# A change to a kernel

A Trainium2 kernel in raw Bass. Each change is traced through the code before it is run; then its result is given, and at the end why.

## The inputs

From the reference program:

~~~python
D_MODEL = 2048
BATCH = 1
SEQ = 256
DEPTH = 2
D_MIX = D_MODEL
GLA_HEADS = 6
GLA_DK = 64
GLA_DV = 128
GLA_GATE_RANK = 16
GLA_GATE_TEMP = 16.0
GLA_CHUNK = 64
GLA_WIDTH = GLA_HEADS * GLA_DV
MLA_HEADS = 6
MLA_Q_LORA = 384
MLA_KV_LORA = 256
MLA_NOPE = 128
MLA_ROPE = 64
MLA_DV = 128
MLA_WIDTH = MLA_HEADS * MLA_DV
ROPE_THETA = 10000.0
Q_BLOCK = 128
CONV_CH = D_MIX - GLA_WIDTH - MLA_WIDTH
CONV_K = 3
EPS = 1e-6
IN_SPLIT_SIZES = (
    GLA_HEADS * GLA_DK,
    GLA_HEADS * GLA_DK,
    GLA_WIDTH,
    2 * GLA_GATE_RANK,
    MLA_Q_LORA,
    MLA_KV_LORA,
    MLA_ROPE,
    CONV_CH,
    CONV_CH,
    CONV_CH,
    D_MIX,
)
IN_DIM = sum(IN_SPLIT_SIZES)
kernel_name = "bidir_hybrid_gla_mla_shortconv_adaln"
_drawn_inputs = setup_inputs
def setup_inputs(seed: int = 0) -> dict:
    key = jax.random.key(seed)
    ks = jax.random.split(key, 24)
    f32 = jnp.float32
    def nrm(k, shape, std):
        return std * jax.random.normal(k, shape, f32)
    def gain(k, shape):
        return 1.0 + 0.1 * jax.random.normal(k, shape, f32)
    L = DEPTH
    offsets = jax.random.randint(ks[2], (BATCH, 1), 0, 1024, dtype=jnp.int32)
    positions = offsets + jnp.arange(SEQ, dtype=jnp.int32)[None, :]
    return {
        "x": nrm(ks[0], (BATCH, SEQ, D_MODEL), 1.0),
        "c": nrm(ks[1], (BATCH, D_MODEL), 1.0),
        "positions": positions,
        "ada_w": nrm(ks[3], (L, D_MODEL, 3 * D_MODEL), 0.5 * D_MODEL ** -0.5),
        "ada_b": nrm(ks[4], (L, 3 * D_MODEL), 0.02),
        "norm_g": gain(ks[5], (L, D_MODEL)),
        "w_in": nrm(ks[6], (L, D_MODEL, IN_DIM), D_MODEL ** -0.5),
        "gla_wg_f": nrm(ks[7], (L, GLA_GATE_RANK, GLA_HEADS * GLA_DK), GLA_GATE_RANK ** -0.5),
        "gla_bg_f": nrm(ks[8], (L, GLA_HEADS * GLA_DK), 0.1),
        "gla_wg_b": nrm(ks[9], (L, GLA_GATE_RANK, GLA_HEADS * GLA_DK), GLA_GATE_RANK ** -0.5),
        "gla_bg_b": nrm(ks[10], (L, GLA_HEADS * GLA_DK), 0.1),
        "gla_norm_g": gain(ks[11], (L, GLA_DV)),
        "mla_q_norm_g": gain(ks[12], (L, MLA_Q_LORA)),
        "mla_kv_norm_g": gain(ks[13], (L, MLA_KV_LORA)),
        "mla_w_uq": nrm(ks[14], (L, MLA_Q_LORA, MLA_HEADS * (MLA_NOPE + MLA_ROPE)), MLA_Q_LORA ** -0.5),
        "mla_w_ukv": nrm(ks[15], (L, MLA_KV_LORA, MLA_HEADS * (MLA_NOPE + MLA_DV)), MLA_KV_LORA ** -0.5),
        "mla_out_g": gain(ks[16], (L, MLA_WIDTH)),
        "conv_w": nrm(ks[17], (L, CONV_K, CONV_CH), CONV_K ** -0.5),
        "conv_out_g": gain(ks[18], (L, CONV_CH)),
        "w_out": nrm(ks[19], (L, D_MIX, D_MODEL), D_MIX ** -0.5),
        "final_g": gain(ks[20], (D_MODEL,)),
    }
def setup_inputs(seed=0):
    import zlib
    import numpy as np
    out = dict(_drawn_inputs(seed))
    spreads = {}
    factors = {'gla_bg_f': 8.0,
     'gla_bg_b': 8.0,
     'gla_norm_g': 3.239,
     'mla_q_norm_g': 8.0,
     'mla_kv_norm_g': 3.119,
     'mla_out_g': 3.348,
     'conv_out_g': 3.967}
    for name, (base, spread) in spreads.items():
        noise = np.random.default_rng([zlib.crc32(name.encode()), seed]).standard_normal(out[name].shape)
        drawn = base * np.exp(spread * noise) if base else spread * noise
        out[name] = __import__('jax').numpy.asarray(drawn.astype(out[name].dtype))
    for name, factor in factors.items():
        out[name] = (out[name] * factor).astype(out[name].dtype)
    return out
~~~

## The kernel

This version passes the check below. Parts that the changes do not touch are left out, as marked.

~~~python
from contextlib import ExitStack
import concourse.bass as bass
from concourse import mybir
P = 128
D = 2048
T = 256
DEPTH = 2
KT = D // P
HEADS = 6
PAIRS = HEADS // 2
DK = 64
CH = 64
NCH = T // CH
RANK = 16
QL, KVL = 384, 256
CONVT = 4
EPS = 1e-6
ROWS = 4
RING, SPLIT = 5, 2
WIDE = 512
ADA_GROUPS = 3 * D // WIDE
SM_SCALE = (128 + 64) ** -0.5
GROUPS = (
    [("latq", 512, ROWS, 4), ("latkv", 256, ROWS, 4), ("gq", 384, ROWS, 4), ("gk", 384, ROWS, 4)]
    + [(f"gv{i}", 384, ROWS, 4) for i in range(2)]
    + [(f"conv{i}", 384, ROWS, 4) for i in range(CONVT)]
    + [(f"uq{i}", 384, 3, 1) for i in range(3)]
    + [(f"kn{i}", 384, 2, 1) for i in range(2)]
    + [(f"vm{i}", 384, 2, 1) for i in range(2)]
    + [(f"z{i}", 512, ROWS, 4) for i in range(4)]
    + [(f"out{i}", 512, ROWS, 4) for i in range(4)]
)
GROUP_AT = {g[0]: n for n, g in enumerate(GROUPS)}
NG = len(GROUPS)
SIDE = 4
CHUNKS = [(n, k) for k in range(4) for n in range(SIDE)] + [
    (n, k) for n, g in enumerate(GROUPS) if n >= SIDE for k in range(g[3])]
NC = len(CHUNKS)
FIRST_CHUNK = {g: min(i for i, (n, _) in enumerate(CHUNKS) if GROUPS[n][0] == g) for g in GROUP_AT}
LAST_CHUNK = {g: max(i for i, (n, _) in enumerate(CHUNKS) if GROUPS[n][0] == g) for g in GROUP_AT}
SIZES = [P * GROUPS[n][1] * GROUPS[n][2] for n, _ in CHUNKS]
STREAM_AT = [sum(SIZES[:i]) for i in range(NC + 1)]
Y_ORDER = [0, 1, 2, 3, 12, 13, 14, 15, 4, 5, 6, 7, 8, 9, 10, 11]
C_NORM, C_ADAB, C_BGF, C_BGB, C_GLAG, C_QG, C_KVG, C_MLAG, C_CW, C_CG = (
    0, 16, 64, 67, 70, 71, 74, 76, 82, 94)
SMALL = 98
K_ONES, K_ID, K_MF, K_MB, K_SCAN, K_SEL, K_SIGN, K_FREQ, K_EPS = 0, 128, 256, 512, 768, 1024, 1025, 1026, 1027
CONST = 1028
GLA_AT = LAST_CHUNK["gv0"]
GLA_STEPS = 5
GLA_OUT = 6
GLAN_AT = GLA_AT + GLA_STEPS * (PAIRS - 1) + GLA_OUT + 1
CONVN_AT = LAST_CHUNK["conv3"] + 2
MLA_AT = LAST_CHUNK["vm1"] + 2
MLAN_AT = MLA_AT + HEADS + 3
PP_GROUPS = [g[0] for g in GROUPS if g[0] not in ("gq", "gk")]
LAT_AT = SIDE * 4
MAGIC = 1.5 * 2.0 ** 23
TWO_PI = (6.28125, 2029 / 2.0 ** 20, 6.283185307179586 - 6.28125 - 2029 / 2.0 ** 20)
def ada_plan(layer):
    first = [(0, g) for j in range(4) for g in (j, 4 + j)] if layer == 0 else []
    after = [(layer + 1, g) for g in range(8)] if layer + 1 < DEPTH else []
    return first + [(layer, g) for g in range(8, 12)] + after
def ada_before(layer, c):
    total = 4 * len(ada_plan(layer))
    if layer:
        return min(total, 4 + (total - 4) * max(c, 0) // (NC - 10))
    if c <= 16:
        return min(32, 8 + 2 * c)
    return min(total, 32 + (total - 32) * (c - 16) // (NC - 26))
def h_due(l, c):
    return l == 0 and c in (3, 7, 11)
def turns_in(l, c):
    if c == 0 or h_due(l, c - 1):
        return range(0)
    return range(ada_before(l, c - 1) // 4, ada_before(l, c) // 4)
ADA_FIRST = [0]
for _l in range(DEPTH):
    ADA_FIRST.append(ADA_FIRST[-1] + 4 * len(ada_plan(_l)))
LOADS = []
for _l in range(DEPTH):
    LOADS += [("a", ADA_FIRST[_l] + n) for n in range(ada_before(_l, 0))]
    if _l == 0:
        LOADS.append(("w", 0))
    for _c in range(NC):
        LOADS += [("w", _l * NC + _c + 1)] if _l * NC + _c + 1 < DEPTH * NC else []
        if _c + 1 < NC:
            LOADS += [("a", ADA_FIRST[_l] + n) for n in range(ada_before(_l, _c), ada_before(_l, _c + 1))]
PLACE = {key: i for i, key in enumerate(LOADS)}
def build(nc, xT, cT, posr, wstream, adastream, wg, small, finalg, const, out):
    F32, F32R, I32 = mybir.dt.float32, mybir.dt.float32r, mybir.dt.int32
    ALU, ACT, AX = mybir.AluOpType, mybir.ActivationFunctionType, mybir.AxisListType
    with ExitStack() as ctx:
        def sb(name, shape, dt=F32):
            return ctx.enter_context(nc.sbuf_tensor(name, shape, dt))
        def bank(name):
            return ctx.enter_context(nc.psum_tensor(name, [P, 512], F32))
        sems = {}
        def sem(name):
            if name not in sems:
                sems[name] = ctx.enter_context(nc.semaphore(name))
            return sems[name]
        x = sb("x", [P, KT, T])
        a_hi = sb("a_hi", [P, KT, T], F32R)
        a_lo = sb("a_lo", [P, KT, T], F32R)
        o = sb("o", [P, KT, T])
        ring = sb("ring", [P, RING, ROWS * WIDE])
        w_hi = sb("w_hi", [P, SPLIT, ROWS * WIDE], F32R)
        w_lo = sb("w_lo", [P, SPLIT, ROWS * WIDE], F32R)
        arow = sb("arow", [P, WIDE])
        acol = sb("acol", [P, DEPTH, 48])
        hscale = sb("hscale", [P, KT])
        ct = sb("ct", [P, KT])
        cz = sb("cz", [P, KT, 32])
        asum = sb("asum", [P, 4])
        kst = sb("kst", [P, CONST])
        par = sb("par", [P, DEPTH, SMALL])
        fing = sb("fing", [P, KT])
        wgs = sb("wgs", [P, DEPTH, 2 * QL])
        pos_i = sb("pos_i", [P, T], I32)
        rope_cos = sb("rope_cos", [P, T])
        rope_sin = sb("rope_sin", [P, T])
        sqx = sb("sqx", [P, 4, T])
        sqo = sb("sqo", [P, 4, T])
        rs = sb("rs", [P, 2 * T])
        rinv = sb("rinv", [P, 2 * T])
        rstd = sb("rstd", [P, T])
        tmp = sb("tmp", [P, 4, T])
        gx = tmp[:, 0:2, :].rearrange("p a b -> p (a b)")
# ... lines 130 to 163 left out
        def chunk_no(l, c):
            return l * NC + c
        def tile_of(l, name, j):
            if name in ("gq", "gk"):
                half = j + 3 * (name == "gk")
                return (ps, pt, pn)[half // 2][:, (half % 2) * T:(half % 2) * T + T]
            return gbanks(l, name)[j // 2][:, (j % 2) * T:(j % 2) * T + T]
        def opens_bank(name, j):
            return (j + 3 * (name == "gk")) % 2 == 0
        def pp_no(l, name):
            return l * len(PP_GROUPS) + PP_GROUPS.index(name)
        def gbanks(l, name):
            n = pp_no(l, name)
            return pp[2 * (n % 2)], pp[2 * (n % 2) + 1]
        def p(l, col, n=1):
            return par[:, l, col:col + n]
        ADA = [(l, g, k) for q in range(DEPTH) for l, g in ada_plan(q) for k in range(4)]
        def slot(kind, n):
            return PLACE[kind, n] % RING
        def landed(eng, kind, n):
            i = PLACE[kind, n]
            eng.wait_ge(sem(f"ring_in{i % RING}"), 16 * (i // RING + 1))
        block = ctx.enter_context(nc.Block())
        @block.sync
        def _(sp):
# ... lines 189 to 191 left out
            sp.dma_start(par[:, :, :], small).then_inc(sem("par_in"), 16)
            for i, (kind, n) in enumerate(LOADS):
                if i >= RING:
                    before, m = LOADS[i - RING]
                    if before == "a":
                        sp.wait_ge(sem("ada_used"), m + 1)
                    else:
                        sp.wait_ge(sem("lo_ready"), m + 1)
                if kind == "a":
                    l, g, k = ADA[n]
                    src, cols = adastream[l, g, k], ROWS * WIDE
                else:
                    l, c = divmod(n, NC)
                    cols = GROUPS[CHUNKS[c][0]][1] * GROUPS[CHUNKS[c][0]][2]
                    src = wstream[l, STREAM_AT[c]:STREAM_AT[c + 1]].rearrange("(p n) -> p n", p=P)
                sp.dma_start(ring[:, i % RING, 0:cols], src).then_inc(sem(f"ring_in{i % RING}"), 16)
                if i == RING - 1:
                    sp.dma_start(x[:, :, :], xT).then_inc(sem("x_in"), 16)
                    sp.dma_start(wgs[DK:P, :, :], wg).then_inc(sem("wg_in"), 16)
# ... lines 211 to 216 left out
        def _(pool):
# ... lines 218 to 220 left out
            def squares(tiles, ready, first):
                for i, t in enumerate(tiles):
                    n = first + i
                    if n >= 4:
                        pool.wait_ge(sem("osq_used"), n - 3)
                    pool.wait_ge(*ready(i))
                    pool.tensor_tensor(sqo[:, n % 4, :], o[:, t, :], o[:, t, :], ALU.mult
                                       ).then_inc(sem("osq_ready"), 1)
            def gate_z(l, i):
                for j in range(2):
# ... lines 231 to 234 left out
                    elif i == 1:
                        pool.wait_ge(sem("onorm_conv"), 4 * (l + 1))
                    else:
                        pool.wait_ge(sem("onorm_mla"), 6 * (l + 1))
                    pool.tensor_tensor(o[:, t:t + 2, :], o[:, t:t + 2, :],
                                       sz[:, j, :].rearrange("p (a b) -> p a b", a=2), ALU.mult
                                       ).then_inc(sem("y_ready"), 1)
            for l in range(DEPTH):
                for pr in range(PAIRS):
                    m = PAIRS * l + pr
# ... lines 245 to 256 left out
        def _(act):
            A = act.activation
            def split_hi(n):
                g, _ = CHUNKS[n % NC]
                cols = GROUPS[g][1] * GROUPS[g][2]
                landed(act, "w", n)
                if n >= SPLIT:
                    act.wait_ge(sem("chunk_done"), n - SPLIT + 1)
                A(w_hi[:, n % SPLIT, 0:cols], ring[:, slot("w", n), 0:cols], ACT.Identity
                  ).then_inc(sem("hi_ready"), 1)
            def ada_rows(m):
                act.wait_ge(sem("ada_used"), 4 * m + 4)
                if m >= 1:
                    act.wait_ge(sem("ada_turned"), m)
                A(arow[:, :], pa[:, :], ACT.Identity).then_inc(sem("arow_ready"), 1)
            def root(psum, lo, hi, width, norms_before):
                if norms_before:
                    act.wait_ge(sem("rinv_ready"), norms_before)
                A(rs[:, lo:hi], psum, ACT.Sqrt, bias=eps, scale=1.0 / width).then_inc(sem("root_ready"), 1)
            def h_hi(l, t):
                act.wait_ge(sem("hmul_ready"), 16 * l + t + 1)
                if t == 0 and l > 0:
                    act.wait_ge(sem("chunk_done"), chunk_no(l, 0))
                if t % 4 == 0:
                    act.wait_ge(sem("shift_ready"), 4 * l + t // 4 + 1)
                A(a_hi[:, t, :], tmp[:, t % 4, :], ACT.Identity, bias=acol[:, l, t:t + 1]
                  ).then_inc(sem("ahi_ready"), 1)
            def square_x(m):
                if m >= 16:
                    act.wait_ge(sem("x_ready"), m - 15)
                if m >= 4:
                    act.wait_ge(sem("xsq_used"), m - 3)
                A(sqx[:, m % 4, :], x[:, m % 16, :], ACT.Square).then_inc(sem("xsq_ready"), 1)
            def y_hi(l, part):
                act.wait_ge(sem("chunk_done"), chunk_no(l, FIRST_CHUNK["z3"] + part) + 1)
                for t in (4 * part, 4 * part + 2):
                    act.wait_ge(sem("y_ready"), 8 * l + t // 2 + 1)
                    copy(a_hi[:, t:t + 2, :], o[:, Y_ORDER[t]:Y_ORDER[t] + 2, :], "yhi_ready")
            def copy(dst, src, done):
                A(dst, src, ACT.Identity).then_inc(sem(done), 1)
            act.wait_ge(sem("c_in"), 16)
            act.wait_ge(sem("cz_zero"), 1)
            A(cz[:, :, 0], ct[:, :], ACT.Silu).then_inc(sem("cz_ready"), 1)
            ada_rows(0)
            act.wait_ge(sem("angle_ready"), 2)
            A(rope_cos[:, :], ang[:, 0:T], ACT.Sin).then_inc(sem("trig"), 1)
            A(rope_sin[:, :], ang[:, T:2 * T], ACT.Sin).then_inc(sem("trig"), 1)
            act.wait_ge(sem("x_in"), 16)
            act.wait_ge(sem("const_in"), 16)
            for m in range(16):
                square_x(m)
            act.wait_ge(sem("xsq_used"), 16)
            root(ps[:, 0:T], 0, T, D, 0)
            split_hi(0)
            for l in range(DEPTH):
                for m in range(1 if l == 0 else 0, ada_before(l, 0) // 4):
                    ada_rows(ADA_FIRST[l] // 4 + m)
                for t in range(4):
                    h_hi(l, t)
                for c, (g, k) in enumerate(CHUNKS):
                    n = chunk_no(l, c)
                    if n + 1 < DEPTH * NC:
                        split_hi(n + 1)
                    if l > 0 and c % 4 == 2 and c < 12:
                        for t in range(c + 2, c + 6):
                            h_hi(l, t)
                    name = GROUPS[g][0]
                    gn = l * NG + g
                    i = int(name[-1]) if name[-1].isdigit() else 0
                    if k == GROUPS[g][3] - 1:
                        act.wait_ge(sem("chunk_done"), n + 1)
                        if name == "latq":
                            b0, b1 = gbanks(l, name)
                            act.wait_ge(sem("rope_used"), 4 * l + 1)
                            copy(lrT[DK:P, :], b0[DK:P, 0:T], "lr_ready")
                            copy(lat[:, 0, :], b0[:, T:2 * T], "lat_ready")
                            copy(lat[:, 1:3, :], b1[:, :].rearrange("p (a b) -> p a b", a=2), "lat_ready")
                        elif name == "latkv":
                            copy(lat[:, 3:5, :], gbanks(l, name)[0][:, :].rearrange("p (a b) -> p a b", a=2),
                                 "lat_ready")
                        elif name == "gk":
                            for i in range(6):
                                copy(o[:, 2 * (i % 3) + i // 3, :], tile_of(l, ("gq", "gk")[i // 3], i % 3),
                                     "gqk_ready")
                        elif name[:2] == "uq":
                            act.wait_ge(sem("rope_used"), 4 * l + i + 2)
                            copy(o[:, 6 + 2 * i, :], tile_of(l, name, 0), "qn_ready")
                            copy(o[:, 7 + 2 * i, :], tile_of(l, name, 2), "qn_ready")
                        elif name[:2] == "kn":
                            for j in range(3):
                                copy(kn[:, 3 * i + j, :], tile_of(l, name, j), "kn_ready")
                        elif name[:2] in ("vm", "gv"):
                            dst, done = (vm, "vm_ready") if name[:2] == "vm" else (gv, "gv_ready")
                            for j in range(2):
                                copy(dst[:, j, 384 * i:384 * i + 384], gbanks(l, name)[j][:, 0:384], done)
                        elif name[:4] == "conv":
                            if i + l > 0:
                                act.wait_ge(sem("u_ready"), 4 * l + i)
                            copy(ccs[:, :], tile_of(l, name, 0), "cc_ready")
                        elif name[0] == "z":
                            for j in range(2):
                                m = 8 * l + 2 * i + j
                                if m >= 2:
                                    act.wait_ge(sem("y_ready"), m - 1)
                                A(sz[:, j, :], gbanks(l, name)[j][:, :], ACT.Silu).then_inc(sem("silu_ready"), 1)
                    if c == LAT_AT:
# ... lines 363 to 433 left out
                    if part == 2:
                        y_hi(l, 3)
                    if name[:3] == "out" and k == 3:
                        for j in range(4):
                            square_x(16 * (l + 1) + 4 * i + j)
                    if c + 1 < NC:
                        for m in range(ada_before(l, c) // 4, ada_before(l, c + 1) // 4):
                            ada_rows(ADA_FIRST[l] // 4 + m)
                    if h_due(l, c):
                        for t in range(c + 1, c + 5):
# ... lines 444 to 447 left out
        def _(pe):
            def ada_chunk(n):
                l, g, k = ADA[n]
                landed(pe, "a", n)
                if k == 0 and n >= 4:
                    pe.wait_ge(sem("ada_biased"), n // 4)
                for r in range(ROWS):
                    mm = pe.matmul(pa[32 * r:32 * r + 32, :], cz[:, ROWS * k + r, :],
                                   ring[:, slot("a", n), r * WIDE:(r + 1) * WIDE],
                                   start=(k == 0), stop=(k == 3))
                mm.then_inc(sem("ada_used"), 1)
            def ada_turn(m):
                pe.wait_ge(sem("arow_ready"), m + 1)
                for j in range(4):
                    mm = pe.transpose(pa[:, j * P:(j + 1) * P], arow[:, j * P:(j + 1) * P], ident)
                mm.then_inc(sem("ada_turned"), 1)
            def xsum(m):
                pe.wait_ge(sem("xsq_ready"), m + 1)
                mm = pe.matmul(ps[:, 0:T], ones, sqx[:, m % 4, :], start=(m % 16 == 0), stop=(m % 16 == 15))
                mm.then_inc(sem("xsq_used"), 1)
            def wait_evacuated(n):
                l, g = divmod(n, len(PP_GROUPS))
                name = PP_GROUPS[g]
                i = int(name[-1]) if name[-1].isdigit() else 0
                if name == "latq":
                    pe.wait_ge(sem("lat_ready"), 3 * l + 2)
# ... lines 474 to 485 left out
                elif name[0] == "z":
                    pe.wait_ge(sem("silu_ready"), 8 * l + 2 * i + 2)
                else:
                    pe.wait_ge(sem("x_ready"), 16 * l + 4 * i + 4)
            def weight_chunk(l, c):
                g, k = CHUNKS[c]
                name, cols, kt, nch = GROUPS[g]
                n = chunk_no(l, c)
                s = n % SPLIT
                pe.wait_ge(sem("lo_ready"), n + 1)
                if k == 0 and name in PP_GROUPS and pp_no(l, name) >= 2:
                    wait_evacuated(pp_no(l, name) - 2)
                if name[:2] in ("uq", "kn", "vm"):
                    base, mv_hi, mv_lo = 0 if name[:2] == "uq" else 3, lat_hi, lat_lo
                    pe.wait_ge(sem("latlo_ready"), 5 * (l + 1))
                else:
                    base, mv_hi, mv_lo = ROWS * k, a_hi, a_lo
                for r in range(kt):
                    if name == "latq":
                        pe.wait_ge(sem("hlo_ready"), 16 * l + base + r + 1)
                    if name == "out0":
                        pe.wait_ge(sem("ylo_ready"), 8 * l + (base + r) // 2 + 1)
                    hi_w = w_hi[:, s, r * cols:(r + 1) * cols]
                    lo_w = w_lo[:, s, r * cols:(r + 1) * cols]
                    first, last = k == 0 and r == 0, k == nch - 1 and r == kt - 1
                    if name[:2] in ("vm", "gv"):
                        for j in range(2):
                            ah = mv_hi[:, base + r, j * P:(j + 1) * P]
                            al = mv_lo[:, base + r, j * P:(j + 1) * P]
                            to = gbanks(l, name)[j][:, 0:cols]
                            pe.matmul(to, ah, hi_w, start=first, stop=False)
                            pe.matmul(to, ah, lo_w, start=False, stop=False)
                            mm = pe.matmul(to, al, hi_w, start=False, stop=last)
                    else:
                        for j in range(cols // P):
                            to = tile_of(l, name, j)
                            hi_j, lo_j = hi_w[:, j * P:(j + 1) * P], lo_w[:, j * P:(j + 1) * P]
                            ah, al = mv_hi[:, base + r, :], mv_lo[:, base + r, :]
                            pe.matmul(to, hi_j, ah, start=first and opens_bank(name, j), stop=False,
                                      skip_group_check=True)
                            pe.matmul(to, hi_j, al, start=False, stop=False, skip_group_check=True)
                            mm = pe.matmul(to, lo_j, ah, start=False, stop=last, skip_group_check=True)
                mm.then_inc(sem("chunk_done"), 1)
            def kv(bk, col, d, n, hh, pr):
                r = (n % 2) * CH
                h = 2 * pr + hh
                return pe.matmul(bk[hh * DK:(hh + 1) * DK, col * P:(col + 1) * P],
                                 keT[r:r + CH, d * 2 + n // 2, hh * DK:(hh + 1) * DK],
                                 gv[r:r + CH, n // 2, h * P:(h + 1) * P], start=True, stop=True)
            def osums(n0, count, to, first, last):
                for i in range(count):
                    pe.wait_ge(sem("osq_ready"), n0 + i + 1)
                    pe.matmul(to(i), ones, sqo[:, (n0 + i) % 4, :], start=first(i), stop=last(i)
                              ).then_inc(sem("osq_used"), 1)
            pe.wait_ge(sem("const_in"), 16)
            pe.wait_ge(sem("cz_ready"), 1)
            for l in range(DEPTH):
                for n in range(ada_before(l, 0)):
                    if l == 0 or n >= 2:
                        ada_chunk(ADA_FIRST[l] + n)
                    if n % 4 == 3:
                        ada_turn((ADA_FIRST[l] + n) // 4)
                    if l == 0 and n == 3:
                        for m in range(16):
                            xsum(m)
                        pe.wait_ge(sem("wg_in"), 16)
                for c, (g, k) in enumerate(CHUNKS):
                    name = GROUPS[g][0]
                    weight_chunk(l, c)
                    for m in turns_in(l, c):
                        ada_turn(ADA_FIRST[l] // 4 + m)
                    if c == LAT_AT:
                        pe.wait_ge(sem("gqk_ready"), 6 * (l + 1))
                        for i in range(5):
                            pe.wait_ge(sem("latsq_ready"), 5 * l + i + 1)
                            pe.matmul(pn[:, (i // 3) * T:(i // 3) * T + T], ones, sqx[:, i % 4, :],
                                      start=i in (0, 3), stop=i in (2, 4)).then_inc(sem("latsq_used"), 1)
                    h = c - MLA_AT - 2
                    if 0 <= h < HEADS:
                        pe.wait_ge(sem("probT_ready"), HEADS * l + h + 1)
                        if h > 0:
                            pe.wait_ge(sem("o_mla"), HEADS * l + h)
                        else:
                            pe.wait_ge(sem("root_ready"), 8 * l + 7)
                        for kt in range(2):
                            mm = pe.matmul(pn[:, 0:T], vm[:, kt, h * P:(h + 1) * P],
                                           probT[:, kt * T:(kt + 1) * T], start=(kt == 0), stop=(kt == 1))
                        mm.then_inc(sem("pv_done"), 1)
                    h = c - MLA_AT - 1
                    if 0 <= h < HEADS:
                        pe.wait_ge(sem("probn_ready"), 2 * (HEADS * l + h) + 2)
                        if h > 0:
                            pe.wait_ge(sem("probT_ready"), HEADS * l + h)
                        else:
                            pe.wait_ge(sem("root_ready"), 8 * l + 6)
                        for kt in range(2):
                            for q in range(2):
                                mm = pe.transpose(pt[:, kt * T + q * P:kt * T + (q + 1) * P],
                                                  prob[:, q, kt * P:(kt + 1) * P], ident)
                        mm.then_inc(sem("prob_used"), 1)
                    h = c - MLA_AT
                    if 0 <= h < HEADS:
                        if h == 0:
                            pe.wait_ge(sem("root_ready"), 8 * l + 5)
                            pe.wait_ge(sem("kr_ready"), 2 * (l + 1))
                            pe.wait_ge(sem("qr_ready"), 3 * (l + 1))
                            pe.wait_ge(sem("qn_ready"), 6 * (l + 1))
                            pe.wait_ge(sem("kn_ready"), 6 * (l + 1))
                            pe.wait_ge(sem("vm_ready"), 4 * (l + 1))
                        else:
                            pe.wait_ge(sem("exp_ready"), 2 * (HEADS * l + h))
                        r = (h % 2) * DK
# ... lines 598 to 603 left out
                    for pr in range(PAIRS):
                        s0 = GLA_AT + GLA_STEPS * pr
                        m = PAIRS * l + pr
                        if c == s0 - 1:
                            pe.wait_ge(sem("lr_ready"), l + 1)
                            if pr == 0:
                                pe.wait_ge(sem("root_ready"), 8 * l + 3)
                            else:
                                pe.wait_ge(sem("gx_ready"), 2 * m)
                            if pr > 1:
# ... lines 614 to 641 left out
                        if c == s0 + 5:
                            pe.wait_ge(sem("keT_ready"), m + 1)
                            pe.wait_ge(sem("gv_ready"), 4 * l + (2 if pr == 0 else 4))
                            for col, (d, n) in enumerate([(0, 0), (0, 2), (1, 2)]):
                                for hh in range(2):
# ... lines 647 to 651 left out
                        if c == s0 + GLA_OUT:
# ... lines 653 to 655 left out
                            for hh in range(2):
# ... lines 657 to 662 left out
                                for d in range(2):
                                    for i in range(3):
                                        n = i + 1 if d == 0 else 2 - i
                                        mm = pe.matmul(bk[:, n * CH:(n + 1) * CH], sta[rows, d, i, :],
                                                       e_q[rows, d, n * CH:(n + 1) * CH], start=False,
                                                       stop=(d == 1 and i == 2), skip_group_check=True)
                            mm.then_inc(sem("pair_done"), 1)
                    for pr in range(PAIRS):
# ... lines 671 to 683 left out
                    if c == MLAN_AT:
                        pe.wait_ge(sem("o_mla"), HEADS * (l + 1))
                        osums(16 * l + 10, 6, lambda i: pn[:, 0:T], lambda i: i == 0, lambda i: i == 5)
                    if c + 1 == NC and l + 1 < DEPTH:
                        for n in range(2):
                            ada_chunk(ADA_FIRST[l + 1] + n)
                    if name[:3] == "out" and k == 3:
                        if name == "out0":
                            pe.wait_ge(sem("exp_ready"), 2 * HEADS * (l + 1))
                        for j in range(4):
                            xsum(16 * (l + 1) + 4 * int(name[3]) + j)
                    if c + 1 < NC:
                        for n in range(ada_before(l, c), ada_before(l, c + 1)):
                            ada_chunk(ADA_FIRST[l] + n)
                    if h_due(l, c):
                        ada_turn(ADA_FIRST[l] // 4 + ada_before(l, c + 1) // 4 - 1)
        @block.vector
        def _(dve):
            told = {}
            def tell(ins, name):
                ins.then_inc(sem(name), 1)
                told[name] = told.get(name, 0) + 1
                told["last"] = name
            def own(name):
                dve.wait_ge(sem(name), told[name])
            def settle():
                own(told["last"])
            def split_lo(n):
                l, c = divmod(n, NC)
                cols = GROUPS[CHUNKS[c][0]][1] * GROUPS[CHUNKS[c][0]][2]
                dve.wait_ge(sem("hi_ready"), n + 1)
                tell(dve.tensor_tensor(w_lo[:, n % SPLIT, 0:cols], ring[:, slot("w", n), 0:cols],
                                       w_hi[:, n % SPLIT, 0:cols], ALU.subtract), "lo_ready")
            def ada_bias(m):
                l, g, _ = ADA[4 * m]
                dve.wait_ge(sem("ada_turned"), m + 1)
                tell(dve.tensor_reduce(asum[:, :], pa[:, :].rearrange("p (j r e) -> p j r e", j=4, e=32)[:, :, :, 0],
                                       AX.X, ALU.add), "ada_read")
                own("ada_read")
                tell(dve.tensor_tensor(acol[:, l, 4 * g:4 * g + 4], asum[:, :], p(l, C_ADAB + 4 * g, 4),
                                       ALU.add), "ada_biased")
            def invert(roots, to):
                settle()
                dve.wait_ge(sem("root_ready"), roots)
                tell(dve.reciprocal(to, rs[:, 0:to.shape[1]]), "rinv_ready")
                own("rinv_ready")
            def h_part(l, part):
                settle()
                four = slice(4 * part, 4 * part + 4)
                tell(dve.scalar_tensor_tensor(hscale[:, four], acol[:, l, 16 + 4 * part:20 + 4 * part], 1.0,
                                              p(l, C_NORM + 4 * part, 4), ALU.add, ALU.mult), "shift_ready")
                own("shift_ready")
                for t in range(4 * part, 4 * part + 4):
                    tell(dve.scalar_tensor_tensor(tmp[:, t % 4, :], x[:, t, :], hscale[:, t:t + 1],
                                                  rstd[:, :], ALU.mult, ALU.mult), "hmul_ready")
                for t in range(4 * part, 4 * part + 4):
                    dve.wait_ge(sem("ahi_ready"), 16 * l + t + 1)
                    tell(dve.scalar_tensor_tensor(a_lo[:, t, :], tmp[:, t % 4, :], acol[:, l, t:t + 1],
                                                  a_hi[:, t, :], ALU.add, ALU.subtract), "hlo_ready")
            def rope(src, rows, dst, done):
                settle()
                tell(dve.tensor_tensor(ropet[0:rows, 0, :], src[0:rows, :], rope_cos[0:rows, :], ALU.mult),
                     "rope_part")
                for r in range(0, rows, 32):
                    other = r + 32 if r % 64 == 0 else r - 32
                    tell(dve.tensor_tensor(ropet[r:r + 32, 1, :], src[other:other + 32, :],
                                           rope_sin[other:other + 32, :], ALU.mult),
                         "rope_used" if r + 32 == rows else "rope_part")
                settle()
                for at in range(0, P, rows):
                    tell(dve.tensor_tensor(dst[at:at + rows, :], ropet[0:rows, 0, :], ropet[0:rows, 1, :], ALU.add),
                         done)
            dve.wait_ge(sem("const_in"), 16)
            dve.wait_ge(sem("pos_in"), 16)
            def chain(ins):
                tell(ins, "setup")
                own("setup")
            chain(dve.tensor_copy(ang[:, 0:T], pos_i[:, :]))
            chain(dve.tensor_scalar(ang[:, 0:T], ang[:, 0:T], kst[:, K_FREQ:K_FREQ + 1], None, ALU.mult))
            chain(dve.tensor_copy(ang[:, T:2 * T], ang[:, 0:T]))
            chain(dve.tensor_scalar(turns[:, 0:T], ang[:, 0:T], 0.15915494309189535, 0.25, ALU.mult, ALU.add))
            chain(dve.tensor_scalar(turns[:, T:2 * T], ang[:, 0:T], 0.15915494309189535, None, ALU.mult))
            chain(dve.tensor_scalar(turns[:, :], turns[:, :], MAGIC, None, ALU.add))
            chain(dve.tensor_scalar(turns[:, :], turns[:, :], MAGIC, None, ALU.subtract))
            for part in TWO_PI:
                chain(dve.scalar_tensor_tensor(ang[:, :], turns[:, :], -part, ang[:, :], ALU.mult, ALU.add))
            chain(dve.tensor_scalar(ang[:, 0:T], ang[:, 0:T], 1.5707963267948966, None, ALU.add))
            tell(dve.tensor_scalar(ang[:, 0:T], ang[:, 0:T], 3.1415925, -3.1415925, ALU.min, ALU.max),
                 "angle_ready")
            tell(dve.tensor_scalar(ang[:, T:2 * T], ang[:, T:2 * T], 3.1415925, -3.1415925, ALU.min, ALU.max),
                 "angle_ready")
            dve.wait_ge(sem("trig"), 2)
            chain(dve.tensor_scalar(rope_sin[:, :], rope_sin[:, :], kst[:, K_SIGN:K_SIGN + 1], None, ALU.mult))
            dve.wait_ge(sem("par_in"), 16)
            dve.wait_ge(sem("x_in"), 16)
            dve.wait_ge(sem("fin_in"), 16)
            dve.wait_ge(sem("u_zero"), 1)
            dve.wait_ge(sem("st_zero"), 1)
            invert(1, rstd[:, :])
            split_lo(0)
            for l in range(DEPTH):
                for m in range(ada_before(l, 0) // 4):
                    if l == 0:
                        ada_bias(m)
                h_part(l, 0)
                for m in range(ada_before(l, 0) // 4):
                    if l > 0:
                        ada_bias(ADA_FIRST[l] // 4 + m)
                for c, (g, k) in enumerate(CHUNKS):
                    n = chunk_no(l, c)
                    if n + 1 < DEPTH * NC:
                        split_lo(n + 1)
                    for m in turns_in(l, c):
                        ada_bias(ADA_FIRST[l] // 4 + m)
                    if l > 0 and c % 4 == 2 and c < 12:
                        h_part(l, c // 4 + 1)
                    name = GROUPS[g][0]
                    if k == GROUPS[g][3] - 1:
                        if name == "latq":
                            dve.wait_ge(sem("chunk_done"), n + 1)
                            rope(tile_of(l, name, 0), DK, kr, "kr_ready")
                        elif name[:2] == "uq":
                            dve.wait_ge(sem("chunk_done"), n + 1)
                            rope(tile_of(l, name, 1), P, qr[:, int(name[2]), :], "qr_ready")
                        elif name[:4] == "conv":
                            i = int(name[4])
                            settle()
                            dve.wait_ge(sem("cc_ready"), 4 * l + i + 1)
                            tell(dve.tensor_tensor(u[:, 1:T + 1], tile_of(l, name, 1), ccs[:, :], ALU.mult), "u_ready")
                            own("u_ready")
                            tell(dve.tensor_scalar(cv[:, 0, :], u[:, 0:T], p(l, C_CW + i), None, ALU.mult), "tap")
                            own("tap")
                            tell(dve.scalar_tensor_tensor(cv[:, 1, :], u[:, 1:T + 1], p(l, C_CW + 4 + i),
                                                          cv[:, 0, :], ALU.mult, ALU.add), "tap")
                            own("tap")
                            tell(dve.scalar_tensor_tensor(cv[:, 0, :], u[:, 2:T + 2], p(l, C_CW + 8 + i),
                                                          cv[:, 1, :], ALU.mult, ALU.add), "tap")
                            own("tap")
                            tell(dve.tensor_tensor(o[:, 12 + i, :], tile_of(l, name, 2), cv[:, 0, :], ALU.mult),
                                 "o_conv")
                        elif name[:3] == "out":
                            i = int(name[3])
                            settle()
                            dve.wait_ge(sem("chunk_done"), n + 1)
                            for j in range(4):
                                t = 4 * i + j
                                tell(dve.scalar_tensor_tensor(x[:, t, :], tile_of(l, name, j), acol[:, l, 32 + t:33 + t],
                                                              x[:, t, :], ALU.mult, ALU.add), "x_ready")
                    if c == LAT_AT + 1:
                        invert(8 * l + 3, rinv[:, :])
                        for i in range(5):
                            half = (i // 3) * T
                            gain = p(l, C_QG + i) if i < 3 else p(l, C_KVG + i - 3)
                            tell(dve.scalar_tensor_tensor(lat[:, i, :], lat[:, i, :], gain,
                                                          rinv[:, half:half + T], ALU.mult, ALU.mult),
# ... lines 839 to 857 left out
                    for pr in range(PAIRS):
# ... lines 859 to 866 left out
                        if c == s0 + 1:
# ... lines 868 to 880 left out
                            for d in range(2):
                                b = cs[:, d * T:(d + 1) * T].rearrange("p (n s) -> p n s", n=NCH)
                                end = b[:, :, CH - 1:CH] if d == 0 else b[:, :, 0:1]
                                tell(dve.tensor_tensor(e_e[:, d, :].rearrange("p (n s) -> p n s", n=NCH),
                                                       end.to_broadcast([P, NCH, CH]), b, ALU.subtract),
                                     "bdiff_ready")
                        if c == s0 + 2:
                            settle()
                            dve.wait_ge(sem("expb_ready"), 2 * m + 2)
                            for d in range(2):
                                b = e_q[:, d, :].rearrange("p (n s) -> p n s", n=NCH)
                                end = b[:, :, CH - 1] if d == 0 else b[:, :, 0]
                                tell(dve.tensor_copy(dec[:, d, :], end), "dec_ready")
                            own("dec_ready")
# ... lines 895 to 943 left out
                    part = c - FIRST_CHUNK["z3"] - 1
                    for q in ([part, 3] if part == 2 else [part] if 0 <= part < 2 else []):
                        for t in (4 * q, 4 * q + 2):
                            dve.wait_ge(sem("yhi_ready"), 8 * l + t // 2 + 1)
                            tell(dve.tensor_tensor(a_lo[:, t:t + 2, :], o[:, Y_ORDER[t]:Y_ORDER[t] + 2, :],
                                                   a_hi[:, t:t + 2, :], ALU.subtract), "ylo_ready")
                    if h_due(l, c):
                        ada_bias(ADA_FIRST[l] // 4 + ada_before(l, c + 1) // 4 - 1)
                        h_part(l, c // 4 + 1)
                invert(8 * (l + 1) + 1, rstd[:, :])
# ... lines 954 to 956 left out
def pack_stream(w_in, w_out, w_uq, w_ukv):
# ... lines 958 to 977 left out
    y_rows = np.concatenate([np.arange(P * t, P * t + P) for t in Y_ORDER])
    out = np.zeros((DEPTH, STREAM_AT[-1]), w_in.dtype)
    for l in range(DEPTH):
        for c, (g, k) in enumerate(CHUNKS):
            name, width, kt, _ = GROUPS[g]
            src = w_uq[l] if name[:2] == "uq" else w_ukv[l] if name[:2] in ("kn", "vm") else \
                w_out[l][y_rows] if name[:3] == "out" else w_in[l]
            rows = src[k * kt * P:(k + 1) * kt * P]
            part = np.where(cols[name] >= 0, rows[:, np.maximum(cols[name], 0)], np.zeros((), w_in.dtype))
            out[l, STREAM_AT[c]:STREAM_AT[c + 1]] = part.reshape(kt, P, width).transpose(1, 0, 2).ravel()
    return out
def kernel(**inputs):
# ... lines 990 to 995 left out
    def tiles(v):
        return np.swapaxes(v.reshape(*v.shape[:-1], -1, P), -1, -2)
    par = np.zeros((P, DEPTH, SMALL), f4)
    put = lambda col, v: par.__setitem__((slice(None), slice(None), slice(col, col + v.shape[-1])),
                                         np.moveaxis(v, 0, 1))
# ... lines 1001 to 1010 left out
    put(C_CG, tiles(a["conv_out_g"]))
    wg = np.zeros((64, DEPTH, 2 * QL), f4)
    wg[0:RANK, :, 0:QL] = a["gla_wg_f"].transpose(1, 0, 2)
    wg[32:32 + RANK, :, QL:] = a["gla_wg_b"].transpose(1, 0, 2)
# ... lines 1015 to 1025 left out
    const[:, K_EPS] = EPS
    ada = a["ada_w"].reshape(DEPTH, 4, ROWS, P, ADA_GROUPS, WIDE).transpose(0, 4, 1, 3, 2, 5)
    arrays = {
        "xT": np.ascontiguousarray(a["x"][0].T.reshape(KT, P, T).transpose(1, 0, 2)),
        "cT": np.ascontiguousarray(tiles(a["c"][0])),
        "posr": np.ascontiguousarray(a["positions"]),
        "wstream": pack_stream(a["w_in"], a["w_out"], a["mla_w_uq"], a["mla_w_ukv"]),
        "adastream": np.ascontiguousarray(ada).reshape(DEPTH, ADA_GROUPS, 4, P, ROWS * WIDE),
        "wg": wg, "small": par, "finalg": np.ascontiguousarray(tiles(a["final_g"])), "const": const,
    }
    nc = _bacc.Bacc("TRN2", target_bir_lowering=False, num_devices=1,
                     dynamic_dma_scratch_size=1024)
    aps = {n: nc.dram_tensor(n, v.shape, _mybir.dt.from_np(v.dtype), kind="ExternalInput").ap()
           for n, v in arrays.items()}
    out = nc.dram_tensor("out", (P, KT, T), _mybir.dt.float32, kind="ExternalOutput").ap()
# ... lines 1041 to 1044 left out
~~~

## The check

Each version is built for the chip and then run in the instruction-level simulator with its race detector on. The run must end, and the outputs must be finite and agree with the reference within bounds. A version can fail by a data race, a semaphore race, a deadlock, NaN or inf, wrong values, a read of memory that it has not written, or a refusal by the build. The simulator fills memory that was never written with NaN and refuses most reads of bytes that still belong to an earlier tile.

## Change 1, to the kernel above

~~~diff
--- before.py
+++ after.py
@@ -16,7 +16,8 @@
 CONVT = 4
 EPS = 1e-6
 ROWS = 4
-RING, SPLIT = 5, 2
+RING, SPLIT = 3, 3
+AHEAD = 2
 WIDE = 512
 ADA_GROUPS = 3 * D // WIDE
 SM_SCALE = (128 + 64) ** -0.5
@@ -81,9 +82,9 @@
 for _l in range(DEPTH):
     LOADS += [("a", ADA_FIRST[_l] + n) for n in range(ada_before(_l, 0))]
     if _l == 0:
-        LOADS.append(("w", 0))
+        LOADS += [("w", n) for n in range(AHEAD)]
     for _c in range(NC):
-        LOADS += [("w", _l * NC + _c + 1)] if _l * NC + _c + 1 < DEPTH * NC else []
+        LOADS += [("w", _l * NC + _c + AHEAD)] if _l * NC + _c + AHEAD < DEPTH * NC else []
         if _c + 1 < NC:
             LOADS += [("a", ADA_FIRST[_l] + n) for n in range(ada_before(_l, _c), ada_before(_l, _c + 1))]
 PLACE = {key: i for i, key in enumerate(LOADS)}
@@ -307,7 +308,8 @@
                 square_x(m)
             act.wait_ge(sem("xsq_used"), 16)
             root(ps[:, 0:T], 0, T, D, 0)
-            split_hi(0)
+            for n in range(AHEAD):
+                split_hi(n)
             for l in range(DEPTH):
                 for m in range(1 if l == 0 else 0, ada_before(l, 0) // 4):
                     ada_rows(ADA_FIRST[l] // 4 + m)
@@ -315,8 +317,8 @@
                     h_hi(l, t)
                 for c, (g, k) in enumerate(CHUNKS):
                     n = chunk_no(l, c)
-                    if n + 1 < DEPTH * NC:
-                        split_hi(n + 1)
+                    if n + AHEAD < DEPTH * NC:
+                        split_hi(n + AHEAD)
                     if l > 0 and c % 4 == 2 and c < 12:
                         for t in range(c + 2, c + 6):
                             h_hi(l, t)
@@ -780,7 +782,8 @@
             dve.wait_ge(sem("u_zero"), 1)
             dve.wait_ge(sem("st_zero"), 1)
             invert(1, rstd[:, :])
-            split_lo(0)
+            for n in range(AHEAD):
+                split_lo(n)
             for l in range(DEPTH):
                 for m in range(ada_before(l, 0) // 4):
                     if l == 0:
@@ -791,8 +794,8 @@
                         ada_bias(ADA_FIRST[l] // 4 + m)
                 for c, (g, k) in enumerate(CHUNKS):
                     n = chunk_no(l, c)
-                    if n + 1 < DEPTH * NC:
-                        split_lo(n + 1)
+                    if n + AHEAD < DEPTH * NC:
+                        split_lo(n + AHEAD)
                     for m in turns_in(l, c):
                         ada_bias(ADA_FIRST[l] // 4 + m)
                     if l > 0 and c % 4 == 2 and c < 12:
~~~

### Trace

1. The diff, hunk by hunk.
   - `RING, SPLIT = 3, 3` and `AHEAD = 2`: `ring` goes from 5 slots to 3, `w_hi` and `w_lo` from 2 to 3. Every `% RING`, `% SPLIT`, `ring_in{i % RING}` and the `i == RING - 1` test shift.
   - `LOADS`: two weight chunks are placed before the chunk loop, then `("w", _l*NC+_c+2)` on each trip. `PLACE` shifts with them.
   - ACT prologue: `split_hi(0)` and `split_hi(1)`. In the loop, `split_hi(n + 2)`.
   - DVE prologue: `split_lo(0)` and `split_lo(1)`. In the loop, `split_lo(n + 2)`.

2. Space. One ring slot holds ROWS * WIDE = 2048 fp32, 8192 bytes per partition. `ring` loses 2 * 8192 = 16384 bytes; `w_hi` and `w_lo` gain 8192 each, 16384 together. Net growth is 0 bytes, so the allocation that fitted still fits.

3. Coverage of the load list. The prologue places w0 and w1. Trip c of layer 0 places w(c+2), up to w(NC+1) at c = NC-1; layer 1 begins at w(NC+2) and the guard ends at w(2*NC-1). Each weight chunk occurs once, and both engines' split loops cover the same numbers. The keys of `PLACE` are complete.

4. Could a third split slot be overwritten while TensorE reads it? `split_hi(n)` waits `chunk_done >= n - SPLIT + 1`, that is n - 2. Chunk 3 goes to slot 0 and waits for `chunk_done` 1, so chunk 0 has finished. For chunk 8 (slot 2) it waits for 6, so chunk 5, the previous holder, is done. `split_lo(n)` waits `hi_ready >= n + 1`, and that increment follows the same ACT wait. TensorE reads `s = n % SPLIT` after `lo_ready >= n + 1`. The split buffers hold.

5. Is a ring slot refilled safely? SP waits on LOADS[i - 3]: `ada_used >= m + 1` for an "a" entry, `lo_ready >= m + 1` for a "w" entry. The DVE subtract comes after the ACT copy through `hi_ready`, so both readers of a weight slot are finished. The landing wait is 16 * (i // 3 + 1) on the slot's own semaphore. The Trainium skill's DMA page says that only the full 16 means that the data landed, and that one semaphore per in-flight slot is needed; the refill wait keeps one DMA per slot. No race comes from this.

6. Start of layer 0. `ada_before(0, 0)` is min(32, 8 + 0) = 8. So places 0 to 7 are a0 to a7, place 8 is w0, place 9 is w1, and place 10 is w2. `ada_before(0, 1)` = 10, so a8 and a9 follow.
   The SP queue by hand with RING = 3:
   - i = 0, 1, 2: a0, a1, a2 without a wait; at i = 2 the `x` and `wg` loads are issued.
   - i = 3: a3 waits `ada_used >= 1`.
   - i = 4: a4 waits 2.
   - i = 5: a5 waits 3.
   - i = 6: a6 waits 4.
   - i = 7: a7 waits 5.
   - i = 8: w0 waits on LOADS[5] = a5, `ada_used >= 6`.

7. TensorE by hand. `ada_chunk(0)` to `ada_chunk(3)` run with no bias wait, bringing `ada_used` to 4. `ada_turn(0)` waits `arow_ready >= 1`; ACT gives that in `ada_rows(0)`, issued early after the `cz` activation. Then 16 `xsum` calls wait on `xsq_ready`. ACT reaches `square_x` after the two Sin activations, which wait `angle_ready >= 2` from the DVE setup chain; that chain waits only for constants and positions. `x_in` was issued at i = 2, before any SP wait for ring reuse. So `xsq_used` reaches 16, and `wg_in` arrives. This part runs through.

8. Next on TensorE is `ada_chunk(4)`: k = 0 and n = 4, so `pe.wait_ge(sem("ada_biased"), n // 4)` asks for `ada_biased >= 1`. Who increments it before then? Only `ada_bias(m)` on DVE. Its first call is `ada_bias(0)` inside `for l in range(DEPTH)`, after the prologue.

9. DVE before that loop: `invert(1, rstd[:, :])` waits `root_ready >= 1`, which ACT's `root(ps[:, 0:T], ...)` gives. Then `split_lo(0)` executes `dve.wait_ge(sem("hi_ready"), 1)`. DVE stays here until ACT has copied w0.

10. ACT after `root`: `split_hi(0)` calls `landed(act, "w", 0)`. PLACE is 8, slot 2, so it waits `ring_in2 >= 16 * (8 // 3 + 1)` = 48. Places 2, 5 and 8 fill that slot. Places 2 and 5 give 32; the last 16 need the DMA at i = 8.

11. Can SP reach i = 8? At i = 7 it waits `ada_used >= 5`, which means that `ada_chunk(4)` must complete. `ada_used` is 4. TensorE waits for `ada_biased` 1, DVE waits for `hi_ready` 1, ACT waits for `ring_in2` 48, and SP waits for `ada_used` 5. The ring closes: SP on PE, PE on DVE, DVE on ACT, ACT on SP.

12. Does anything break this cycle? Suppose the wait at i = 7 were not counted: i = 8 still asks for `ada_used >= 6`, also behind `ada_chunk(4)`. The only printed `ada_used` increment is in `ada_chunk`. ACT's next work, `ada_rows(1)`, comes after the prologue splits and would give no `ada_biased`. The Pool lines printed never increment any of the four semaphores. As a cross-check with five slots: w0 at place 8 waits on LOADS[3] = a3, `ada_used >= 4`, and a7 waits on a2. Both are met before the bias wait, so `split_lo(0)` could pass first. Three slots remove exactly that slack.

13. The second prologue split is no easier: w1 at place 9 waits on a6, `ada_used >= 7`, again behind the first bias. It is not reached, since `split_hi(0)` already stops.

14. Weighing. The split-slot counts, the refill guards and the SBUF total all close. The start-up cycle depends on fixed semaphore targets and each engine's program order, with no timing in it, and it lies before the first weight chunk. No race or wrong value is found ahead of it. The forecast is a hang at start-up, with `ada_used` at 4, `ada_biased` at 0 and `hi_ready` at 0.

Verdict before the run: it deadlocks (chance of passing: 2 in 100).

### Result

The version deadlocked.

~~~text
DeadlockException: Deadlock detected!
simulate(): machine quiescent with 64 timeline(s) still parked — deadlock:
  core 0 I-2076: parked on SemWait { wait: SyncWait { sync_type: semaphore, id: 176, ant_name: Some("ada_biased"), wait_mode: sem_ge_imm, wait_value: Some(1), wait_reg: None }, receive_overhead_ns: 29 }
  core 0 I-603: parked on SemWait { wait: SyncWait { sync_type: semaphore, id: 117, ant_name: Some("expb_ready"), wait_mode: sem_ge_imm, wait_value: Some(2), wait_reg: None }, receive_overhead_ns: 35 }
[cut]
~~~

## Trying a fix

Steps 8 to 11 found it. I-2076 is parked on `ada_biased` for value 1, the wait of `ada_chunk(4)`. The cut message's `expb_ready` value 2 is I-603's. The repair must run `ada_bias(0)` before `split_lo(0)`; the load order and both new depths can stay.

~~~diff
--- before.py
+++ after.py
@@ -783,8 +783,9 @@
             dve.wait_ge(sem("st_zero"), 1)
             invert(1, rstd[:, :])
+            ada_bias(0)
             for n in range(AHEAD):
                 split_lo(n)
             for l in range(DEPTH):
-                for m in range(ada_before(l, 0) // 4):
+                for m in range(1, ada_before(l, 0) // 4):
                     if l == 0:
                         ada_bias(m)
~~~

`ada_bias(0)` needs only `ada_turned` 1, so `ada_chunk(4)` onwards run, `ada_used` passes 6 and 7, and w0 and w1 land. The loop starts at 1, so each bias still occurs once. The risk is a later cycle in the shorter ring. With two ada loads per trip each load waits on its counterpart one trip back, and the four at the start of layer 1 also close. Left-out waits remain a small risk. Chance of passing: 88 in 100.

The patched version passed the check.

The run confirms that `ada_bias(0)` ahead of `split_lo(0)` removes the hang and that no later cycle stops the shorter ring; the patched version was not run on a chip. The patch cures the fault and gives up no part of the change. It adds no new cross-engine wait: `ada_turn(0)` precedes the `xsum` calls that `invert` already waits for. Placing `ada_bias(0)` before `invert` would serve too.

## Why change 1 failed

The rule, that each wait needs an increment reachable in program order, comes from the code. The kernel before the change also ran `split_lo(0)` ahead of the first bias. Five slots protected it: w0's refill waited on a3, which TensorE consumes before any bias wait. The Trainium skill's page on debugging hangs names unsatisfiable semaphore waits as a cause of hangs, so a chip would hang too.

The trace in hindsight. The cause forecast is the real one. Steps 6 to 11 decided it, and the parked wait on `ada_biased` confirms step 8. The waits of SP, ACT and DVE follow from the code. Step 12 leaned on printed Pool lines only, and the deadlock settles that no unseen line supplies the missing increment. The patched version keeps the three split slots and the three ring slots, so what steps 2 to 5 concluded stands in the simulator.

To carry over. When a ring shared by two load streams gets fewer slots, recount which use each early load's refill guard now waits for, and check that no engine must consume that load before it gives the increment which that use needs.
